# Moving the third feed-forward weight sum from the vector engine to GPSIMD, with the vector-sum semaphore split in two

A Trainium2 kernel in raw Bass, reviewed for correctness before it was run.

## The reference

~~~python
import math
import jax, jax.numpy as jnp
from jax import lax
import numpy as np
D_MODEL = 1024
BATCH = 1
SEQ = 512
DEPTH = 2
CHUNK = 64
N_MIXERS = 4
Q_BLOCK = 128
EPS = 1e-6
NEG_INF = -1e30
CONV_WIDTH = 3
MLA_HEADS = 16
MLA_Q_LORA = 256
MLA_KV_LORA = 256
MLA_NOPE = 64
MLA_ROPE = 32
MLA_V = 64
ROPE_THETA = 10000.0
GMLP_BLOCK = 128
GMLP_HALF = 2 * D_MODEL
GMLP_GROUPS = 8
GMLP_GC = GMLP_HALF // GMLP_GROUPS
SWA_WINDOW = 128
WIN_CHUNKS = SWA_WINDOW // CHUNK
WIN_KEYS = WIN_CHUNKS * CHUNK
SWA_Q_HEADS = 16
SWA_KV_HEADS = 4
SWA_GROUP = SWA_Q_HEADS // SWA_KV_HEADS
SWA_HD = 64
REL_BUCKETS = 32
REL_MAX_DIST = 128
FFN_HIDDEN = ((8 * D_MODEL + 3 * 256 - 1) // (3 * 256)) * 256
kernel_name = "hybrid_chunk_causal_interleaved_trunk"
def n_layers_of(m):
    return len(range(m, DEPTH, N_MIXERS))
def rms_norm(x, g):
    xf = x.astype(jnp.float32)
    y = xf * lax.rsqrt(jnp.mean(xf * xf, axis=-1, keepdims=True) + EPS)
    return (y * g.astype(jnp.float32)).astype(x.dtype)
def layer_norm(x, g, b):
    xf = x.astype(jnp.float32)
    mu = jnp.mean(xf, axis=-1, keepdims=True)
    xc = xf - mu
    y = xc * lax.rsqrt(jnp.mean(xc * xc, axis=-1, keepdims=True) + EPS)
    return (y * g.astype(jnp.float32) + b.astype(jnp.float32)).astype(x.dtype)
def rope_tables(seq, dim):
    inv = ROPE_THETA ** (-jnp.arange(0, dim, 2, dtype=jnp.float32) / dim)
    ang = jnp.arange(seq, dtype=jnp.float32)[:, None] * inv[None, :]
    return jnp.cos(ang), jnp.sin(ang)
def apply_rope(x, cos, sin):
    x1, x2 = jnp.split(x.astype(jnp.float32), 2, axis=-1)
    return jnp.concatenate([x1 * cos - x2 * sin, x2 * cos + x1 * sin], axis=-1).astype(x.dtype)
def t5_bucket(rel):
    half = REL_BUCKETS // 2
    max_exact = half // 2
    ret = jnp.where(rel > 0, half, 0)
    n = jnp.abs(rel)
    nf = jnp.maximum(n, 1).astype(jnp.float32)
    large = max_exact + (jnp.log(nf / max_exact) / math.log(REL_MAX_DIST / max_exact)
                         * (half - max_exact)).astype(jnp.int32)
    large = jnp.minimum(large, half - 1)
    return ret + jnp.where(n < max_exact, n, large)
def short_conv_mixer(h, w_in, conv_w, w_out):
    b_gate, c_gate, xt = jnp.split(h @ w_in, 3, axis=-1)
    z = c_gate * xt
    conv = lax.conv_general_dilated(
        z, conv_w[:, None, :], window_strides=(1,), padding=[(CONV_WIDTH - 1, 0)],
        dimension_numbers=('NWC', 'WIO', 'NWC'), feature_group_count=D_MODEL)
    return (b_gate * conv) @ w_out
def mla_mixer(h, w_dq, q_g, w_uq, w_dkv, kv_g, w_ukv, w_o):
    bsz, s, _ = h.shape
    cq = rms_norm(h @ w_dq, q_g)
    q = (cq @ w_uq).reshape(bsz, s, MLA_HEADS, MLA_NOPE + MLA_ROPE)
    q_nope, q_rope = q[..., :MLA_NOPE], q[..., MLA_NOPE:]
    ckv = h @ w_dkv
    c_kv = rms_norm(ckv[..., :MLA_KV_LORA], kv_g)
    kv = (c_kv @ w_ukv).reshape(bsz, s, MLA_HEADS, MLA_NOPE + MLA_V)
    k_nope, v = kv[..., :MLA_NOPE], kv[..., MLA_NOPE:]
    cos, sin = rope_tables(s, MLA_ROPE)
    q_rope = apply_rope(q_rope, cos[:, None, :], sin[:, None, :])
    k_rope = apply_rope(ckv[..., MLA_KV_LORA:], cos, sin)
    scale = (MLA_NOPE + MLA_ROPE) ** -0.5
    pos = jnp.arange(s)
    outs = []
    for j in range(s // Q_BLOCK):
        q0, q1 = j * Q_BLOCK, (j + 1) * Q_BLOCK
        kend = q1
        logits = (jnp.einsum('bqhd,bkhd->bhqk', q_nope[:, q0:q1], k_nope[:, :kend])
                  + jnp.einsum('bqhr,bkr->bhqk', q_rope[:, q0:q1], k_rope[:, :kend]))
        logits = logits.astype(jnp.float32) * scale
        mask = (pos[None, :kend] // CHUNK) <= (pos[q0:q1, None] // CHUNK)
        logits = jnp.where(mask[None, None], logits, NEG_INF)
        p = jax.nn.softmax(logits, axis=-1).astype(v.dtype)
        outs.append(jnp.einsum('bhqk,bkhd->bqhd', p, v[:, :kend]))
    o = jnp.concatenate(outs, axis=1).reshape(bsz, s, MLA_HEADS * MLA_V)
    return o @ w_o
def gmlp_mixer(h, w_in, ln_g, ln_b, w_s, b_s, w_out):
    bsz, s, _ = h.shape
    uv = jax.nn.gelu(h @ w_in)
    u, v = uv[..., :GMLP_HALF], uv[..., GMLP_HALF:]
    v = layer_norm(v, ln_g, ln_b)
    v = v.reshape(bsz, s // GMLP_BLOCK, GMLP_BLOCK, GMLP_GROUPS, GMLP_GC)
    t = jnp.arange(GMLP_BLOCK)
    mask = (t[None, :] // CHUNK) <= (t[:, None] // CHUNK)
    ws = jnp.where(mask[None], w_s, jnp.zeros_like(w_s))
    z = jnp.einsum('gts,bnsgc->bntgc', ws, v) + b_s.T[None, None, :, :, None]
    return (u * z.reshape(bsz, s, GMLP_HALF)) @ w_out
def window_keys(t):
    nc = t.shape[1]
    tp = jnp.concatenate([jnp.zeros_like(t[:, :WIN_CHUNKS - 1]), t], axis=1)
    return jnp.concatenate([tp[:, w:w + nc] for w in range(WIN_CHUNKS)], axis=2)
def swa_sink_mixer(h, w_qkv, sinks, w_o, rel_bias):
    bsz, s, _ = h.shape
    nc = s // CHUNK
    qkv = h @ w_qkv
    qw, kvw = SWA_Q_HEADS * SWA_HD, SWA_KV_HEADS * SWA_HD
    q = qkv[..., :qw].reshape(bsz, nc, CHUNK, SWA_KV_HEADS, SWA_GROUP, SWA_HD)
    k = qkv[..., qw:qw + kvw].reshape(bsz, nc, CHUNK, SWA_KV_HEADS, SWA_HD)
    v = qkv[..., qw + kvw:].reshape(bsz, nc, CHUNK, SWA_KV_HEADS, SWA_HD)
    kw, vw = window_keys(k), window_keys(v)
    logits = jnp.einsum('bcqhgd,bckhd->bchgqk', q, kw).astype(jnp.float32) * SWA_HD ** -0.5
    qi = jnp.arange(CHUNK)
    kj = jnp.arange(WIN_KEYS)
    rel = kj[None, :] - (WIN_CHUNKS - 1) * CHUNK - qi[:, None]
    bias = rel_bias[t5_bucket(rel)].astype(jnp.float32)
    bias = bias.transpose(2, 0, 1).reshape(SWA_KV_HEADS, SWA_GROUP, CHUNK, WIN_KEYS)
    logits = logits + bias[None, None]
    key_chunk = jnp.arange(nc)[:, None] - (WIN_CHUNKS - 1) + kj[None, :] // CHUNK
    valid = key_chunk >= 0
    logits = jnp.where(valid[None, :, None, None, None, :], logits, NEG_INF)
    sink = jnp.broadcast_to(
        sinks.astype(jnp.float32).reshape(SWA_KV_HEADS, SWA_GROUP)[None, None, :, :, None, None],
        logits.shape[:-1] + (1,))
    p = jax.nn.softmax(jnp.concatenate([logits, sink], axis=-1), axis=-1)[..., :-1]
    o = jnp.einsum('bchgqk,bckhd->bcqhgd', p.astype(vw.dtype), vw)
    return o.reshape(bsz, s, qw) @ w_o
def swiglu_ffn(h, w_gate, w_up, w_down):
    return (jax.nn.silu(h @ w_gate) * (h @ w_up)) @ w_down
def setup_inputs(seed: int = 0) -> dict:
    key = jax.random.key(seed)
    ks = iter(jax.random.split(key, 40))
    f32 = jnp.float32
    def w(shape, fan_in):
        return jax.random.normal(next(ks), shape, f32) * fan_in ** -0.5
    def gain(shape):
        return 1.0 + 0.05 * jax.random.normal(next(ks), shape, f32)
    na, nb, ncm, nd = (n_layers_of(m) for m in range(N_MIXERS))
    d = D_MODEL
    return {
        "x": jax.random.normal(next(ks), (BATCH, SEQ, d), f32),
        "norm_mix_g": gain((DEPTH, d)),
        "norm_ffn_g": gain((DEPTH, d)),
        "ffn_w_gate": w((DEPTH, d, FFN_HIDDEN), d),
        "ffn_w_up": w((DEPTH, d, FFN_HIDDEN), d),
        "ffn_w_down": w((DEPTH, FFN_HIDDEN, d), FFN_HIDDEN),
        "final_norm_g": gain((d,)),
        "rel_bias": 0.5 * jax.random.normal(next(ks), (REL_BUCKETS, SWA_Q_HEADS), f32),
        "conv_w_in": w((na, d, 3 * d), d),
        "conv_w": w((na, CONV_WIDTH, d), CONV_WIDTH),
        "conv_w_out": w((na, d, d), d),
        "mla_w_dq": w((nb, d, MLA_Q_LORA), d),
        "mla_q_norm_g": gain((nb, MLA_Q_LORA)),
        "mla_w_uq": w((nb, MLA_Q_LORA, MLA_HEADS * (MLA_NOPE + MLA_ROPE)), MLA_Q_LORA),
        "mla_w_dkv": w((nb, d, MLA_KV_LORA + MLA_ROPE), d),
        "mla_kv_norm_g": gain((nb, MLA_KV_LORA)),
        "mla_w_ukv": w((nb, MLA_KV_LORA, MLA_HEADS * (MLA_NOPE + MLA_V)), MLA_KV_LORA),
        "mla_w_o": w((nb, MLA_HEADS * MLA_V, d), MLA_HEADS * MLA_V),
        "gmlp_w_in": w((ncm, d, 2 * GMLP_HALF), d),
        "gmlp_ln_g": gain((ncm, GMLP_HALF)),
        "gmlp_ln_b": 0.02 * jax.random.normal(next(ks), (ncm, GMLP_HALF), f32),
        "gmlp_w_s": w((ncm, GMLP_GROUPS, GMLP_BLOCK, GMLP_BLOCK), GMLP_BLOCK),
        "gmlp_b_s": gain((ncm, GMLP_GROUPS, GMLP_BLOCK)),
        "gmlp_w_out": w((ncm, GMLP_HALF, d), GMLP_HALF),
        "swa_w_qkv": w((nd, d, (SWA_Q_HEADS + 2 * SWA_KV_HEADS) * SWA_HD), d),
        "swa_sinks": jax.random.normal(next(ks), (nd, SWA_Q_HEADS), f32),
        "swa_w_o": w((nd, SWA_Q_HEADS * SWA_HD, d), SWA_Q_HEADS * SWA_HD),
    }
def reference(x, norm_mix_g, norm_ffn_g, ffn_w_gate, ffn_w_up, ffn_w_down, final_norm_g,
              rel_bias, conv_w_in, conv_w, conv_w_out, mla_w_dq, mla_q_norm_g, mla_w_uq,
              mla_w_dkv, mla_kv_norm_g, mla_w_ukv, mla_w_o, gmlp_w_in, gmlp_ln_g, gmlp_ln_b,
              gmlp_w_s, gmlp_b_s, gmlp_w_out, swa_w_qkv, swa_sinks, swa_w_o):
    for i in range(DEPTH):
        m, j = i % N_MIXERS, i // N_MIXERS
        h = rms_norm(x, norm_mix_g[i])
        if m == 0:
            y = short_conv_mixer(h, conv_w_in[j], conv_w[j], conv_w_out[j])
        elif m == 1:
            y = mla_mixer(h, mla_w_dq[j], mla_q_norm_g[j], mla_w_uq[j], mla_w_dkv[j],
                          mla_kv_norm_g[j], mla_w_ukv[j], mla_w_o[j])
        elif m == 2:
            y = gmlp_mixer(h, gmlp_w_in[j], gmlp_ln_g[j], gmlp_ln_b[j], gmlp_w_s[j],
                           gmlp_b_s[j], gmlp_w_out[j])
        else:
            y = swa_sink_mixer(h, swa_w_qkv[j], swa_sinks[j], swa_w_o[j], rel_bias)
        x = x + y
        h = rms_norm(x, norm_ffn_g[i])
        x = x + swiglu_ffn(h, ffn_w_gate[i], ffn_w_up[i], ffn_w_down[i])
    return rms_norm(x, final_norm_g)
_drawn_inputs = setup_inputs
def setup_inputs(seed=0):
    import zlib
    import numpy as np
    out = dict(_drawn_inputs(seed))
    spreads = {}
    factors = {'mla_q_norm_g': 8.0, 'mla_kv_norm_g': 8.0}
    for name, (base, spread) in spreads.items():
        noise = np.random.default_rng([zlib.crc32(name.encode()), seed]).standard_normal(out[name].shape)
        drawn = base * np.exp(spread * noise) if base else spread * noise
        out[name] = __import__('jax').numpy.asarray(drawn.astype(out[name].dtype))
    for name, factor in factors.items():
        out[name] = (out[name] * factor).astype(out[name].dtype)
    return out
~~~

## The kernel before

This version passed the check below.

Parts that the change does not touch are left out, as marked.

~~~python
from contextlib import ExitStack
import concourse.bass as bass
from concourse import mybir
F32 = mybir.dt.float32
F32R = mybir.dt.float32r
ACT = mybir.ActivationFunctionType
ALU = mybir.AluOpType
ds = bass.ds
P = 128
EPS = 1e-6
X_BANK, X_BANKS = 3, 4
STAT_BANK = 7
OPS = 7
X_OF = [0, 1, 2, 3, 5, 4, 6]
def make_plan():
    shape = {
        "conv_in": (3, 8, [0, 1, 2], 3, [0, 1, 2]),
        "conv_out": (4, 2, [0, 1, 2, 3], 4, [0, 1, 2, 3]),
        "latent": (5, 1, [0, 1, 2, 3, 0], 5, [0, 1, 2, 3, 4]),
        "kv_up": (4, 1, [2, 3, 0, 1], 0, []),
        "q_up": (4, 1, [2, 3, 0, 1], 0, []),
        "mla_out": (4, 2, [0, 1, 2, 3], 4, [0, 1, 2, 3]),
# ... lines 23 to 51 left out
def trunk_kernel(nc, w, consts, out):
    x_dram = w["x"].rearrange("b s d -> (b s) d")
    out_dram = out.rearrange("b s d -> (b s) d")
    S, D = x_dram.shape
    F = w["ffn_w_gate"].shape[2]
    DC = D // P
    FC = F // P
    TB = S // P
    HEADS, NOPE, ROPE, VD = 16, 64, 32, 64
    QK = NOPE + ROPE
    HALF = ROPE // 2
    LORA = w["mla_w_dq"].shape[2]
    LC = LORA // P
    SCALE = float(QK) ** -0.5
    PAIRS = HEADS // 2
    GROUP = 4
    GROUPS = HEADS // GROUP
# ... lines 69 to 77 left out
    G_ROWS = at
    L_OFF = [P * j * (j + 1) // 2 for j in range(TB)]
    L_COLS = L_OFF[-1] + TB * P
    PT_OFF = {0: 0, 1: 512, 3: 896, 2: 1024}
    with ExitStack() as ctx:
        cursor = [0]
        ARENA = 207 * 1024
        arena = ctx.enter_context(nc.sbuf_tensor("arena", [P, ARENA // 4], F32))
        base = nc.sbuf_base - ARENA
        def place(name, dims, dt, offset=None):
            size = 4
            for n in dims[1:]:
# ... lines 90 to 115 left out
        _, TMP, TMP_END = place("tmp_region", [P, 3848], F32)
# ... lines 117 to 121 left out
        N = S // 2
# ... lines 123 to 150 left out
        LAT = DC
        FREE_HI, FREE_LO = HID + (LAT + 2 * LC) * S * 4, HL + (LAT + 2 * LC) * S * 4
# ... lines 153 to 174 left out
        KP = FC // 2
        UNITS = [(0, 2), (2, 2), (4, 2), (6, 2), (8, 2), (10, 1)]
        GROUPS_K = [(0, 4), (4, 4), (8, 3)]
        GROUP_UNITS = (2, 4, 6)
# ... lines 179 to 198 left out
        ps = ctx.enter_context(nc.psum_tensor("ps", [P, 8, 512], F32))
        def sem(name):
            return ctx.enter_context(nc.semaphore(name))
# ... lines 202 to 211 left out
        sum_hi_done, sum_lo_done = sem("sum_hi_done"), sem("sum_lo_done")
        stat_done, root_done, inv_done = sem("stat_done"), sem("root_done"), sem("inv_done")
        conv_step, y_new, y_hi, y_lo = sem("conv_step"), sem("y_new"), sem("y_hi"), sem("y_lo")
        inv_spread, inv_picked, gain_row_in = sem("inv_spread"), sem("inv_picked"), sem("gain_row_in")
        chain_in = [sem(f"chain_in{j}") for j in range(3)]
        side_in = [sem(f"side_in{j}") for j in range(3)]
        own_in = [sem(f"own_in{j}") for j in range(3)]
        chain_added = [sem(f"chain_added{j}") for j in range(3)]
        side_added = [sem(f"side_added{j}") for j in range(3)]
        dw_hi, dw_lo, dw_used = sem("dw_hi"), sem("dw_lo"), sem("dw_used")
        dx_sum, dx_hi, dx_lo = sem("dx_sum"), sem("dx_hi"), sem("dx_lo")
        h_turned, h_copied, tile_done = sem("h_turned"), sem("h_copied"), sem("tile_done")
        added, squared, part_done, gained_done = sem("added"), sem("squared"), sem("part_done"), sem("gained_done")
        root_of, inv_of = sem("root_of"), sem("inv_of")
        h_new, back_turned, back_squared = sem("h_new"), sem("back_turned"), sem("back_squared")
        x_back = sem("x_back")
        xg_new, t_new, x_op_split, x_op_done = sem("xg_new"), sem("t_new"), sem("x_op_split"), sem("x_op_done")
        pair_in = [sem("pair_in_gate"), sem("pair_in_up")]
        sum_done, sum_ve, op_hi, op_lo, op_used = sem("sum_done"), sem("sum_ve"), sem("op_hi"), sem("op_lo"), sem("op_used")
        s1_done, s1_read, w_u3_done, c12_done = sem("s1_done"), sem("s1_read"), sem("w_u3_done"), sem("c12_done")
        c11_done, u2_done, u2_full = sem("c11_done"), sem("u2_done"), sem("u2_full")
        set_read, gate_new, act_done, res_new = sem("set_read"), sem("gate_new"), sem("act_done"), sem("res_new")
        rope_step, k_rope_done = sem("rope_step"), sem("k_rope_done")
        lat_sq, lat_added, ms_done, lat_scaled = sem("lat_sq"), sem("lat_added"), sem("ms_done"), sem("lat_scaled")
        log_done, lat_eps_done = sem("log_done"), sem("lat_eps_done")
        lat_hi, lat_lo = sem("lat_hi"), sem("lat_lo")
        k_prod, k_out, v_prod, v_out = sem("k_prod"), sem("k_out"), sem("v_prod"), sem("v_out")
        k_rope_in, q_tables_in = sem("k_rope_in"), sem("q_tables_in")
        q_prod, q_nope, q_rot = sem("q_prod"), sem("q_nope"), sem("q_rot")
        q_rope_in = [sem(f"q_rope_in{pair}") for pair in range(PAIRS)]
        s_prod, s_read, exp_done = sem("s_prod"), sem("s_read"), sem("exp_done")
        rec_done, p_ready, p_turned = sem("rec_done"), sem("p_ready"), sem("p_turned")
        pt_front, pt_back, pv_done = sem("pt_front"), sem("pt_back"), sem("pv_done")
        o_hi, o_lo = sem("o_hi"), sem("o_lo")
        inv_ready = sem("inv_ready")
        stored = sem("stored")
        out_final = [sem("out_final_ve"), sem("out_final_sc")]
# ... lines 249 to 265 left out
        EVERY = (0, 1)
# ... lines 267 to 270 left out
        BACK, BACK_BANK = [4, 5, 6, 7, 0, 1, 2, 3], [2, 3, 4, 5, 6, 7, 2, 3]
        PRODUCTS = [
# ... lines 273 to 280 left out
        LAST_P = OPS - 1
        UNIT_ORDER = list(range(42))
        UNIT_NO = {n: i + 1 for i, n in enumerate(UNIT_ORDER)}
# ... lines 284 to 297 left out
        W_NS, USED_NS, SUM_NS, X_NS = 42, 41, 12, 21
# ... lines 299 to 328 left out
        def down_w_lo(eng, l, n):
            pos, u = divmod(n, 6)
            eng.wait_ge(dw_hi, W_NS * l + UNIT_NO[n])
            nc.vector.tensor_tensor(w_slot(n, 1), w_buffer(PRODUCTS[pos][1], u), w_slot(n, 0).bitcast(F32),
                                    ALU.subtract).then_inc(dw_lo, 1)
        def down_x_sum(eng, l, pos, g):
            if PRODUCTS[pos][0] != "sum":
                return
            if pos == 1:
                eng.wait_ge(op_used, 2 * OPS * PAIRS_F * (l + 1))
                eng.wait_ge(h_new, PAIRS_F * l + sum(GROUPS_K[g]))
                a, b, op = hid_block("A21", g), hid_block("A22", g), ALU.subtract
# ... lines 341 to 346 left out
        def down_x_hi(eng, l, pos, g):
            if pos == 0:
                eng.wait_ge(h_new, PAIRS_F * l + sum(GROUPS_K[g]))
                if g == 2:
                    eng.wait_ge(op_used, 2 * OPS * PAIRS_F * (l + 1))
            elif PRODUCTS[pos][0] == "sum":
                eng.wait_ge(dx_sum, SUM_NS * l + 3 * (pos - 1) + g + 1)
# ... lines 354 to 356 left out
        def down_x_lo(eng, l, pos, g):
            eng.wait_ge(dx_hi, X_NS * l + 3 * pos + g + 1)
            nc.vector.tensor_tensor(x_slot(g)[:, 1], x_source(pos, g), x_slot(g)[:, 0].bitcast(F32),
                                    ALU.subtract).then_inc(dx_lo, 1)
        def source(name, i, u):
            if name == "conv_in":
# ... lines 363 to 428 left out
        def prepare(eng, make, name, i, u):
# ... lines 430 to 435 left out
            make(eng, name, i + ahead // ub, ahead % ub)
        def product(acc, wh, wl, xh, xl, first, last):
            nc.tensor.matmul(acc, wh, xh, start=first, stop=False)
            nc.tensor.matmul(acc, wh, xl, start=False, stop=False)
            return nc.tensor.matmul(acc, wl, xh, start=False, stop=last)
        def tile_wait(eng, name, i, t):
# ... lines 442 to 446 left out
            else:
                wait(eng, tile_free, i * tb + (plan["prev_tile"][T0[name] + tb + t] - tb + 1))
        def chunk_products(name, i, u, ks, ready, ready0, bank=None):
            pe = nc.tensor
            v, s, _, _ = unit_numbers(name, i, u)
# ... lines 452 to 469 left out
        early, late, every = list(range(DC - 1)), [DC - 1], list(range(DC))
        def first_two(name, ready, ready0, norm=None):
            chunk_products(name, 0, 0, early, ready, ready0)
            at = 4 if norm == 2 else 2
# ... lines 474 to 479 left out
        X_POOL = DC - 3
        def squares_before(n):
            return (0, X_POOL, X_POOL + DC, X_POOL + 2 * DC, X_POOL + 3 * DC)[n]
        ROOT = {0: 0, 1: 1, 2: 2, 3: 5, 4: 6}
        SQ_NEW = [X_POOL, X_POOL + DC - 1]
# ... lines 485 to 503 left out
        Q_BANK = [6, 7, 3, 6, 7, 3, 6, 7, 6, 7, 6, 7]
# ... lines 505 to 508 left out
        PAIRS_F = FC // 2
        def group_no(l, i, par):
            return i * 2 + (2 * PAIRS_F * l + par)
        def op_no(l, i, par, p):
            return i * (2 * OPS) + (2 * OPS * PAIRS_F * l + OPS * par + p)
        def after(l, i, par):
            if par == 0:
                return l, i, 1
            return l, i + 1, 0
        def blocks(par):
            even, odd = pair_raw[:, par, 0:DC:2, :], pair_raw[:, par, 1:DC:2, :]
            return {"A11": even[:, :, P:2 * P], "A12": odd[:, :, P:2 * P],
                    "A21": even[:, :, 0:P], "A22": odd[:, :, 0:P]}
        def wide(part, n):
            return part[:, n, :].rearrange("p (c m) -> p c m", m=P)
        def part_of(par, part):
            b = blocks(par)
            if part == 0:
                return slice(0, 1), b["A11"].unsqueeze(1)
            if part == 1:
                return slice(1, 4), w_sum[:, 0:3, :].rearrange("p n (c m) -> p n c m", m=P)
            if part == 2:
                return slice(5, 6), w_sum[:, 3:4, :].rearrange("p n (c m) -> p n c m", m=P)
            return slice(4, 7, 2), pair_raw[:, par, 1:DC:2, :].rearrange("p c (n m) -> p n c m", m=P)[:, ::-1]
        PART_SIZE, PART_DONE, USED_BEFORE = [1, 3, 1, 2], [1, 4, 5, 7], [1, 4, 6, 7]
        READY = [1, 4, 4, 4, 7, 5, 7]
        def four(part):
            return part.rearrange("p n (c m) -> p n c m", m=P)
        def make_op_hi(eng, l, i, par, part):
            if part in (0, 3):
                wait(eng, pair_in[par], i * 16 + 16 * (PAIRS_F * l + 1))
            else:
                wait(eng, sum_done, i * 4 + (4 * PAIRS_F * l + 2 * par + 2))
                wait(eng, sum_ve, i * 4 + (4 * PAIRS_F * l + 2 * par + part))
            slots, src = part_of(par, part)
            nc.scalar.activation(four(op_w_hi[:, slots, :]), src, ACT.Copy).then_inc(op_hi, PART_SIZE[part])
        def make_op_lo(eng, l, i, par, part):
            wait(eng, op_hi, op_no(l, i, par, 0) + PART_DONE[part])
            slots, src = part_of(par, part)
            nc.vector.tensor_tensor(four(op_w_lo[:, slots, :]), src, four(op_w_hi[:, slots, :]).bitcast(F32),
                                    ALU.subtract).then_inc(op_lo, PART_SIZE[part])
        block = ctx.enter_context(nc.Block())
        @block.sync
        def _(sp):
            def load_x(c):
                n = D // 4
                sp.dma_start(x_nat[:, :, c * n:(c + 1) * n],
                             x_dram.rearrange("(t p) d -> p t d", p=P)[:, :, c * n:(c + 1) * n]).then_inc(x_in[c], 16)
            sp.dma_start(ident, consts[:, 0:P]).then_inc(ident_in, 16)
            load_x(0)
            load_unit(sp, "conv_in", 0, 0)
            load_x(1)
# ... lines 561 to 563 left out
            def load_group(l, i, par):
                if isinstance(i, int):
                    sp.wait_ge(w_lo, U0[("conv_out", "mla_out")[l]] + 6 + 2 * par)
                else:
                    wait_apart(sp, op_lo, op_no(l, i, par, 0) - OPS)
                m = (gates, ups)[par][l]
                sp.dma_start(pair_raw[:, par, :, :], m[:, :, ds(i * (2 * P), 2 * P)]).then_inc(pair_in[par], 16)
            def load_down(l):
                for u in range(6):
                    if u % 2 == 0:
                        sp.wait_ge(op_lo, op_no(l, PAIRS_F - 1, 1, 0) + (0, OPS, OPS)[u // 2])
                    sp.dma_start(w_buffer("chain", u), down_rows(l, u, 0, 0)).then_inc(chain_in[u // 2], 16)
                sp.wait_ge(op_used, 2 * OPS * PAIRS_F * (l + 1))
                for u in range(6):
                    if u % 2 == 0:
# ... lines 579 to 624 left out
            sp.wait_ge(stored, 16 * TB)
        def latents(pool):
            pool.wait_ge(tile_done, 2)
            pool.dma_start(mask[:, :], consts[:, P:P + S]).then_inc(tables_in, 16)
            for n, table in enumerate((k_own, k_other)):
                pool.dma_start(table[:, :], consts[:, P + (n + 3) * S:P + (n + 4) * S]).then_inc(tables_in, 16)
            for n, table in enumerate((q_cos, q_sin)):
                pool.dma_start(table[:, :], consts[:, P + (n + 1) * S:P + (n + 2) * S]).then_inc(q_tables_in, 16)
        @block.gpsimd
        def _(pool):
            nc.gpsimd.memset(mean[:, :], 1.0 / D).then_inc(mean_set, 1)
            nc.gpsimd.memset(small[:, :], EPS).then_inc(mean_set, 1)
            nc.gpsimd.memset(z[:, 0:2], 0.0).then_inc(z_pad, 1)
            def load_gains(row, g):
                n = g.shape[0]
                pool.dma_start(gain_rows[row:row + n, :], g).then_inc(gain_in, 16)
            load_gains(rows["ffn0"], w["norm_ffn_g"].rearrange("l (r c) -> (l r) c", c=P))
            load_gains(rows["final"], w["final_norm_g"].rearrange("(r c) -> r c", c=P))
# ... lines 643 to 645 left out
            def add_square(m):
                pool.wait_ge(x_copied, m + 1)
                wait(pool, sq_added, m)
                nc.gpsimd.tensor_tensor(sq[:, :], xT[:, m, :], xT[:, m, :], ALU.mult).then_inc(sq_new, 1)
                pool.wait_ge(sq_new, m + 1)
                pool.wait_ge(sq_zero, 1)
                nc.gpsimd.tensor_tensor(sq_sum[:, :], sq_sum[:, :], sq[:, :], ALU.add).then_inc(sq_added, 1)
            def weight_sums(l, i, par):
                b = blocks(par)
                done = i * 4 + (4 * PAIRS_F * l + 2 * par)
                free = op_no(l, i, par, 0) - OPS
                wait(pool, pair_in[par], i * 16 + 16 * (PAIRS_F * l + 1))
                if not isinstance(free, int) or free >= 0:
                    wait(pool, op_lo, free + 4)
                    wait(pool, sum_done, done)
                nc.gpsimd.tensor_tensor(wide(w_sum, 0), b["A21"], b["A22"], ALU.add).then_inc(sum_done, 1)
                if not isinstance(free, int) or free >= 0:
                    wait(pool, op_lo, free + 4)
                    wait(pool, sum_ve, done)
                wait(pool, sum_done, done + 1)
                nc.gpsimd.tensor_tensor(wide(w_sum, 1), wide(w_sum, 0), b["A11"], ALU.subtract).then_inc(sum_done, 1)
            def ffn(l):
                with pool.Fori(1, PAIRS_F) as i:
                    for par in range(2):
                        weight_sums(l, i, par)
            nc.gpsimd.memset(sq_sum[:, :], 0.0).then_inc(sq_zero, 1)
            for m in range(X_POOL):
                add_square(m)
            def normalise(hd):
                par = hd % 2
                for n, js in enumerate(((3, 1), (2, 0))):
                    pool.wait_ge(rec_done, 2 * hd + n + 1)
                    for j in js:
                        blk = prob[:, par, L_OFF[j]:L_OFF[j] + (j + 1) * P]
                        ins = nc.gpsimd.tensor_scalar(blk, blk, rec[:, par, j:j + 1], 1.0, ALU.mult, ALU.mult)
                ins.then_inc(p_ready, 1)
            def o_weights_lo(u):
                v, s, _, _ = unit_numbers("mla_out", 0, u)
                pool.wait_ge(w_hi, v + 1)
                if u == 0:
                    pool.wait_ge(w_lo, v)
                nc.gpsimd.tensor_tensor(wgt_lo[:, s, :], raw[:, s, :], wgt_hi[:, s, :].bitcast(F32),
                                        ALU.subtract).then_inc(w_lo, 1)
            def down_sums(l):
                for pos, buffer, odd, half in ((1, "chain", 0, 1), (2, "chain", 1, 1), (4, "side", 0, 1), (6, "chain", 1, 0)):
# ... lines 691 to 693 left out
                    for u in range(6):
                        pool.wait_ge(dw_lo, W_NS * l + UNIT_NO[6 * (2 if pos == 6 else pos - 1) + u])
                        pool.dma_start(w_buffer(buffer, u), down_rows(l, u, odd, half), accum_op=ALU.add
                                       ).then_inc({"chain": chain_added, "side": side_added}[buffer][u // 2], 16)
# ... lines 698 to 709 left out
        def _(sc):
# ... lines 711 to 764 left out
            conv_body(DC - 1)
            def x_op_hi_of(l, c, step, first, last):
                sc.wait_ge(t_new, DC * 2 * l + 4 * c + (1, 3, 4)[step])
                nc.scalar.activation(x_op_hi[:, c, first:last, :], stage[:, first + 1:last + 1, :],
# ... lines 769 to 796 left out
            def ffn(l, n_root):
                def copy_u2(g, op0, bank):
                    wait(sc, op_used, op0 + 3)
                    wait(sc, w_u3_done, g)
                    nc.scalar.activation(u2, ps[:, bank, 0:N], ACT.Copy).then_inc(u2_done, 1)
                def group(i, par, first=False):
                    g, op0 = group_no(l, i, par), op_no(l, i, par, 0)
                    nxt = after(l, i, par)
                    wait(sc, op_used, op0 + 1)
                    wait(sc, s1_read, g)
                    if first and par:
# ... lines 808 to 814 left out
                    for part in range(1, 4):
                        wait(sc, op_used, op0 + USED_BEFORE[part])
                        make_op_hi(sc, *nxt, part)
                        if par and part == 1:
                            wait(sc, gate_new, i + (PAIRS_F * l + 1))
                            nc.scalar.activation(gate, gate, ACT.Silu).then_inc(act_done, 1)
                def down_group():
                    i = PAIRS_F - 1
                    g, op0 = group_no(l, i, 1), op_no(l, i, 1, 0)
                    sc.wait_ge(op_used, op0 + 1)
                    sc.wait_ge(s1_read, g)
                    nc.scalar.activation(s1[:, :], ps[:, 4, 0:N], ACT.Copy).then_inc(s1_done, 1)
                    sc.wait_ge(op_used, op0 + 2)
                    down_w_hi(sc, l, 0)
                    down_x_hi(sc, l, 0, 0)
# ... lines 830 to 832 left out
                    down_x_hi(sc, l, 0, 1)
                    sc.wait_ge(op_used, op0 + 4)
                    down_w_hi(sc, l, 1)
                    sc.wait_ge(op_used, op0 + 6)
                    down_w_hi(sc, l, 2)
                    sc.wait_ge(op_used, op0 + OPS)
                    sc.wait_ge(c11_done, g + 1)
                    down_w_hi(sc, l, 3)
# ... lines 841 to 1031 left out
        def _(ve):
# ... lines 1033 to 1037 left out
            for m in range(DC):
                ve.wait_ge(x_hi, m + 1)
                nc.vector.scalar_tensor_tensor(xg_lo[:, m, :], ps[:, X_BANK + m % X_BANKS, :],
                                               gain[:, rows["mix0"] + m:rows["mix0"] + m + 1],
                                               xg_hi[:, m, :].bitcast(F32), ALU.mult, ALU.subtract).then_inc(x_lo, 1)
                if m in (0, 3):
                    u = m // 3
                    ve.wait_ge(front_hi, u + 1)
                    nc.vector.tensor_tensor(wgt_lo[:, u, 0:512], raw[:, u, 0:512], wgt_hi[:, u, 0:512].bitcast(F32),
                                            ALU.subtract).then_inc(front_lo, 1)
                    ve.wait_ge(w_hi, u + 1)
                    nc.vector.tensor_tensor(wgt_lo[:, u, 512:1024], raw[:, u, 512:1024],
                                            wgt_hi[:, u, 512:1024].bitcast(F32), ALU.subtract).then_inc(w_lo, 1)
                elif m == 6:
                    unit_lo(ve, *plan["home"][2])
# ... lines 1053 to 1064 left out
            ve.wait_ge(sq_rest, 3)
            nc.vector.tensor_tensor(sum_lo[:, :], c_r[:, :], sum_hi[:, :].bitcast(F32), ALU.subtract).then_inc(sum_lo_done, 1)
            ve.wait_ge(z_pad, 1)
            ve.wait_ge(gain_ready, 2)
            ve.wait_ge(inv_ready, 1)
            ve.wait_ge(sum_lo_done, 1)
            def conv_body(i, first=False, bank=0):
# ... lines 1072 to 1096 left out
                nc.vector.tensor_tensor(chunk(hid_lo, i), y[:, :], chunk(hid_hi, i).bitcast(F32),
                                        ALU.subtract).then_inc(y_lo, 1)
                if not first:
                    prepare(ve, unit_lo, "conv_in", i, 2)
            conv_body(0, first=True)
            conv_body(1, bank=X_BANK)
            with ve.Fori(2, DC - 1) as i:
                conv_body(i)
            conv_body(DC - 1)
            def first_sums(l):
                b = blocks(1)
                done = 4 * PAIRS_F * l + 2
                ve.wait_ge(pair_in[1], 16 * (PAIRS_F * l + 1))
                ve.wait_ge(op_lo, op_no(l, 0, 1, 0) - OPS + 4)
                ve.wait_ge(sum_done, done)
                nc.vector.tensor_tensor(wide(w_sum, 0), b["A21"], b["A22"], ALU.add).then_inc(sum_done, 1)
                third_sum(l, 0, 1)
                ve.wait_ge(sum_done, done + 1)
                nc.vector.tensor_tensor(wide(w_sum, 1), wide(w_sum, 0), b["A11"], ALU.subtract).then_inc(sum_done, 1)
            def third_sum(l, i, par):
                b = blocks(par)
                wait(ve, pair_in[par], i * 16 + 16 * (PAIRS_F * l + 1))
                wait(ve, op_lo, op_no(l, i, par, 0) - OPS + 4)
                nc.vector.tensor_tensor(wide(w_sum, 2), b["A11"], b["A21"], ALU.subtract).then_inc(sum_ve, 1)
            def fourth_sum(l, i, par):
                wait(ve, sum_done, i * 4 + (4 * PAIRS_F * l + 2 * par + 2))
                wait(ve, op_lo, op_no(l, i, par, 0) - OPS + 5)
                nc.vector.tensor_tensor(wide(w_sum, 3), blocks(par)["A12"], wide(w_sum, 1), ALU.subtract).then_inc(sum_ve, 1)
            def residual(m, bank, used):
                wait(ve, w_used, used)
                nc.vector.tensor_tensor(chunk(xT, m), ps[:, bank, :], chunk(xT, m), ALU.add).then_inc(tile_free, 1)
            def x_op_lo_of(l, c, step, first, last):
                ve.wait_ge(x_op_split, 12 * l + 3 * c + step + 1)
                nc.vector.tensor_tensor(x_op_lo[:, c, first:last, :], stage[:, first + 1:last + 1, :],
                                        x_op_hi[:, c, first:last, :].bitcast(F32), ALU.subtract).then_inc(x_op_done, 1)
            def out_body(name, i):
                l = int(name == "mla_out")
                for u in range(4):
                    m = 4 * i + u
                    c = m // 2
                    t0 = DC * 2 * l + 4 * c
                    def weights(m):
                        if 0 <= m < 4:
                            unit_lo(ve, name, 1, m)
                        elif m >= 4:
                            make_op_lo(ve, l, 0, 0, m - 4)
# ... lines 1143 to 1151 left out
                    if m % 2 == 0:
                        nc.vector.tensor_tensor(stage[:, 2, :], stage[:, 0, :], stage[:, 1, :],
                                                ALU.subtract).then_inc(t_new, 1)
                        if m == 4:
                            third_sum(l, 0, 0)
# ... lines 1157 to 1159 left out
                    else:
                        ve.wait_ge(t_new, t0 + 1)
                        nc.vector.tensor_tensor(stage[:, 3, :], stage[:, 5, :], stage[:, 2, :],
                                                ALU.subtract).then_inc(t_new, 1)
                        nc.vector.tensor_tensor(stage[:, 4, :], stage[:, 5, :], stage[:, 0, :],
                                                ALU.subtract).then_inc(t_new, 1)
                        ve.wait_ge(t_new, t0 + 2)
                        nc.vector.tensor_tensor(stage[:, 7, :], stage[:, 6, :], stage[:, 3, :],
                                                ALU.subtract).then_inc(t_new, 1)
                        x_op_lo_of(l, c, 1, 2, 4)
                        add_square()
                        x_op_lo_of(l, c, 2, 4, 7)
                        if m == DC - 1:
                            weights(m)
            out_body("conv_out", 0)
            out_body("conv_out", 1)
            def ffn(l, n_inv):
                def group(i, par, first=False, last=False):
                    g, op0 = group_no(l, i, par), op_no(l, i, par, 0)
                    nxt = None if last and par else after(l, i, par)
                    then = None if last else after(*nxt)
                    b0 = 4 * par
                    pair = hid[:, ds(i * 2, 2), :].rearrange("p a (h n) -> p (a h) n", h=2)
                    to = pair if par else gate
                    def weights(part):
                        if nxt is not None:
                            make_op_lo(ve, *nxt, part)
                        else:
                            down_w_lo(ve, l, part)
                    early = first and par == 0
                    if early:
                        first_sums(l)
                    weights(0)
                    if nxt is not None:
                        fourth_sum(*nxt)
                    else:
                        down_x_lo(ve, l, 0, 0)
                    wait(ve, op_used, op0 + 5)
                    wait(ve, s1_done, g + 1)
                    if not par:
# ... lines 1200 to 1213 left out
                        wait(ve, u2_full, g - 2 * l)
                    nc.vector.tensor_tensor(w_u3[:, :, :], ps[:, b0 + 2, :].rearrange("p (h n) -> p h n", h=2),
                                            u2.unsqueeze(1).broadcast_to([P, 2, N]), ALU.add).then_inc(w_u3_done, 1)
                    if nxt is None:
                        down_x_lo(ve, l, 0, 1)
                    else:
                        weights(2)
                    wait(ve, op_used, op0 + 7)
                    wait(ve, w_u3_done, g + 1)
                    if early:
                        ve.wait_ge(s1_read, g + 1)
                    wait(ve, c11_done, g + 1)
                    nc.vector.tensor_tensor(to[:, 2, :], ps[:, b0 + 3, N:S], w_u3[:, 0, :], ALU.add).then_inc(c12_done, 1)
                    nc.vector.tensor_tensor(to[:, 0:2, :], ps[:, b0 + 2:b0 + 4, 0:N],
                                            w_u3[:, 1, :].unsqueeze(1).broadcast_to([P, 2, N]),
                                            ALU.add).then_inc(set_read, 1)
                    if nxt is not None:
                        weights(3)
                    if then is not None:
                        third_sum(*then)
                    if first and par == 0:
                        ve.wait_ge(inv_ready, n_inv + 1)
                    wait(ve, c12_done, g + 1)
                    wait(ve, set_read, g + 1)
                    if par:
                        wait(ve, act_done, i + (PAIRS_F * l + 1))
                        nc.vector.tensor_tensor(pair, pair, gate, ALU.mult).then_inc(h_new, 1)
                    else:
                        wide_gate = gate.rearrange("p (a h) n -> p a (h n)", a=2)
                        nc.vector.tensor_tensor(wide_gate, wide_gate, inv[:, :].unsqueeze(1).broadcast_to([P, 2, S]),
                                                ALU.mult).then_inc(gate_new, 1)
                for par in range(2):
                    group(0, par, first=True)
                with ve.Fori(1, PAIRS_F - 1) as i:
                    for par in range(2):
                        group(i, par)
                for par in range(2):
                    group(PAIRS_F - 1, par, last=True)
# ... lines 1252 to 1272 left out
            def down(l):
# ... lines 1274 to 1281 left out
                ve.wait_ge(inv_picked, 2 * l + 1)
                nc.vector.tensor_scalar(minus_inv, inv_col, -1.0, None, ALU.mult).then_inc(inv_picked, 1)
                for n in UNIT_ORDER[4:]:
                    pos, r = divmod(n, 6)
# ... lines 1286 to 1308 left out
            def back_lo(i):
                m = BACK[i]
                ve.wait_ge(x_hi, DC + i + 1)
                nc.vector.scalar_tensor_tensor(xg_lo[:, m, :], xT[:, m, :],
                                               gain[:, rows["mix1"] + m:rows["mix1"] + m + 1],
                                               xm_hi[:, m, :].bitcast(F32), ALU.mult, ALU.subtract).then_inc(x_lo, 1)
            ffn(0, 1)
            down(0)
# ... lines 1317 to 1354 left out
            def latent_lo(k, g):
                c_ = (c_kv, c_q)[k]
                for c in range(LC):
                    n = LC * k + c
                    ve.wait_ge(lat_hi, n + 1)
                    nc.vector.scalar_tensor_tensor(hid_lo[:, LAT + n, :], c_[:, c, :],
                                                   gain[:, rows[g] + c:rows[g] + c + 1],
                                                   hid_hi[:, LAT + n, :].bitcast(F32), ALU.mult,
                                                   ALU.subtract).then_inc(lat_lo, 1)
            unit_lo(ve, "latent", 0, 3)
            ve.wait_ge(sq_added, squares_before(3))
            ve.wait_ge(sum_hi_done, 2)
            nc.vector.tensor_tensor(sum_lo[:, :], sq_sum[:, :], sum_hi[:, :].bitcast(F32), ALU.subtract).then_inc(sum_lo_done, 1)
            ve.wait_ge(stat_done, 3)
            nc.vector.tensor_scalar(lat_eps[:, :], ps[:, STAT_BANK, :], EPS, EPS, ALU.add, ALU.mult).then_inc(lat_eps_done, 1)
# ... lines 1370 to 1403 left out
            nc.vector.tensor_tensor(lat_sum_lo[:, :], lat_square[:, 0, :], lat_sum_hi[:, :].bitcast(F32),
                                    ALU.subtract).then_inc(sum_lo_done, 1)
            prepare(ve, unit_lo, "latent", 0, LC + 2)
            latent_mean(1)
# ... lines 1408 to 1430 left out
            def row_low(hd, ns=(0, 1, 2, 3)):
# ... lines 1432 to 1434 left out
                for n in ns:
                    j = (3, 1, 2, 0)[n]
                    W = (j + 1) * P
# ... lines 1438 to 1461 left out
            def head_out(pair):
                ve.wait_ge(o_hi, pair + 1)
                nc.vector.tensor_tensor(hid_lo[:, pair, :], ps[:, 6 + pair % 2, :], hid_hi[:, pair, :].bitcast(F32),
                                        ALU.subtract).then_inc(o_lo, 1)
            rotate(0)
            rotate(1)
# ... lines 1468 to 1520 left out
        def _(pe):
# ... lines 1522 to 1543 left out
            keep_warm(3)
            def wide_phase(name, ready, ready0, norm=None):
                first_two(name, ready, ready0, norm)
                for u in range(2, shape[name][0]):
# ... lines 1548 to 1609 left out
            wide_phase("conv_out", y_lo, 0)
            def seven_product(l, i, par, p, ks, first=False, last=False):
                bank, half = ((0, 0), (2, 0), (1, 1) if first else (0, 0), (2, 1), (1, 0), (3, 1), (3, 0))[p]
                g = group_no(l, i, par)
                if ks[0] == 0:
                    wait(pe, op_lo, op_no(l, i, par, 0) + READY[p])
                    if p == 0:
                        wait(pe, set_read, g - 1)
# ... lines 1618 to 1621 left out
                if p == 4 and not first:
# ... lines 1623 to 1626 left out
                    for k in ks:
                        ins = nc.tensor.matmul(acc, op_w_lo[:, p, k * P:(k + 1) * P], x_op_hi[:, k, x, :],
                                               start=False, stop=k == DC // 2 - 1)
                    ins.then_inc(op_used, 1)
                    return
                if p == 2 and last:
                    for k in ks:
# ... lines 1634 to 1636 left out
                        ins = nc.tensor.matmul(acc, op_w_lo[:, p, k * P:(k + 1) * P], x_op_hi[:, k, x, :], start=False,
                                               stop=k == DC // 2 - 1, skip_group_check=True)
                    ins.then_inc(op_used, 1)
                    return
                if p == 2 and not first:
# ... lines 1642 to 1645 left out
                    for k in ks:
                        ins = nc.tensor.matmul(acc, op_w_lo[:, p, k * P:(k + 1) * P], x_op_hi[:, k, x, :], start=False,
                                               stop=k == DC // 2 - 1, skip_group_check=True)
                    ins.then_inc(op_used, 1)
                    return
                for k in ks:
# ... lines 1652 to 1656 left out
                if ks[-1] == DC // 2 - 1:
                    ins.then_inc(op_used, 1)
            def seven_phase(l, norm):
                tile0 = T0[("conv_out", "mla_out")[l]] + 4
# ... lines 1661 to 1828 left out
            def logits(hd):
# ... lines 1830 to 1832 left out
                for n, js in enumerate(((3,), (1,), (2, 0))):
                    if hd:
                        pe.wait_ge(s_read, 3 * (hd - 1) + n + 1)
                    for j in js:
                        W = (j + 1) * P
# ... lines 1838 to 1956 left out
_INS = ["x", "norm_mix_g", "norm_ffn_g", "ffn_w_gate", "ffn_w_up", "ffn_w_down", "final_norm_g", "conv_w_in",
# ... lines 1958 to 1973 left out
def kernel(**inputs):
# ... lines 1975 to 1979 left out
    for name in _INS:
        a = np.ascontiguousarray(inputs[name])
        arrays[f"in_{name}"] = a
        args[name] = nc.dram_tensor(f"in_{name}", a.shape, mybir.dt.from_np(a.dtype), kind="ExternalInput").ap()
# ... lines 1984 to 1986 left out
    consts = nc.dram_tensor("constants", table.shape, F32, kind="ExternalInput").ap()
    out = nc.dram_tensor("out", shape, F32, kind="ExternalOutput").ap()
# ... lines 1989 to 1992 left out
~~~

## The change

The seven-product feed-forward scheme needs four weight sums per group. For i = 1..10 GPSIMD made the first two and the vector engine the third and fourth. This version makes the third sum, A11 - A21, on GPSIMD at the end of `weight_sums` and drops it from the vector engine's group loop, which shortens the vector engine's work per group. The shared counter `sum_ve` becomes `sum_third` and `sum_fourth`, so each consumer waits for exactly the sum it reads.

~~~diff
--- before.py
+++ after.py
@@ -226,9 +226,10 @@
         h_new, back_turned, back_squared = sem("h_new"), sem("back_turned"), sem("back_squared")
         x_back = sem("x_back")
         xg_new, t_new, x_op_split, x_op_done = sem("xg_new"), sem("t_new"), sem("x_op_split"), sem("x_op_done")
         pair_in = [sem("pair_in_gate"), sem("pair_in_up")]
-        sum_done, sum_ve, op_hi, op_lo, op_used = sem("sum_done"), sem("sum_ve"), sem("op_hi"), sem("op_lo"), sem("op_used")
+        sum_done, sum_third, sum_fourth = sem("sum_done"), sem("sum_third"), sem("sum_fourth")
+        op_hi, op_lo, op_used = sem("op_hi"), sem("op_lo"), sem("op_used")
         s1_done, s1_read, w_u3_done, c12_done = sem("s1_done"), sem("s1_read"), sem("w_u3_done"), sem("c12_done")
         c11_done, u2_done, u2_full = sem("c11_done"), sem("u2_done"), sem("u2_full")
         set_read, gate_new, act_done, res_new = sem("set_read"), sem("gate_new"), sem("act_done"), sem("res_new")
         rope_step, k_rope_done = sem("rope_step"), sem("k_rope_done")
@@ -538,9 +539,9 @@
             if part in (0, 3):
                 wait(eng, pair_in[par], i * 16 + 16 * (PAIRS_F * l + 1))
             else:
                 wait(eng, sum_done, i * 4 + (4 * PAIRS_F * l + 2 * par + 2))
-                wait(eng, sum_ve, i * 4 + (4 * PAIRS_F * l + 2 * par + part))
+                wait(eng, sum_third if part == 1 else sum_fourth, group_no(l, i, par) + 1)
             slots, src = part_of(par, part)
             nc.scalar.activation(four(op_w_hi[:, slots, :]), src, ACT.Copy).then_inc(op_hi, PART_SIZE[part])
         def make_op_lo(eng, l, i, par, part):
             wait(eng, op_hi, op_no(l, i, par, 0) + PART_DONE[part])
@@ -660,11 +661,12 @@
                     wait(pool, sum_done, done)
                 nc.gpsimd.tensor_tensor(wide(w_sum, 0), b["A21"], b["A22"], ALU.add).then_inc(sum_done, 1)
                 if not isinstance(free, int) or free >= 0:
                     wait(pool, op_lo, free + 4)
-                    wait(pool, sum_ve, done)
+                    wait(pool, sum_fourth, group_no(l, i, par))
                 wait(pool, sum_done, done + 1)
                 nc.gpsimd.tensor_tensor(wide(w_sum, 1), wide(w_sum, 0), b["A11"], ALU.subtract).then_inc(sum_done, 1)
+                nc.gpsimd.tensor_tensor(wide(w_sum, 2), b["A11"], b["A21"], ALU.subtract).then_inc(sum_third, 1)
             def ffn(l):
                 with pool.Fori(1, PAIRS_F) as i:
                     for par in range(2):
                         weight_sums(l, i, par)
@@ -1116,13 +1118,13 @@
             def third_sum(l, i, par):
                 b = blocks(par)
                 wait(ve, pair_in[par], i * 16 + 16 * (PAIRS_F * l + 1))
                 wait(ve, op_lo, op_no(l, i, par, 0) - OPS + 4)
-                nc.vector.tensor_tensor(wide(w_sum, 2), b["A11"], b["A21"], ALU.subtract).then_inc(sum_ve, 1)
+                nc.vector.tensor_tensor(wide(w_sum, 2), b["A11"], b["A21"], ALU.subtract).then_inc(sum_third, 1)
             def fourth_sum(l, i, par):
                 wait(ve, sum_done, i * 4 + (4 * PAIRS_F * l + 2 * par + 2))
                 wait(ve, op_lo, op_no(l, i, par, 0) - OPS + 5)
-                nc.vector.tensor_tensor(wide(w_sum, 3), blocks(par)["A12"], wide(w_sum, 1), ALU.subtract).then_inc(sum_ve, 1)
+                nc.vector.tensor_tensor(wide(w_sum, 3), blocks(par)["A12"], wide(w_sum, 1), ALU.subtract).then_inc(sum_fourth, 1)
             def residual(m, bank, used):
                 wait(ve, w_used, used)
                 nc.vector.tensor_tensor(chunk(xT, m), ps[:, bank, :], chunk(xT, m), ALU.add).then_inc(tile_free, 1)
             def x_op_lo_of(l, c, step, first, last):
@@ -1176,9 +1178,8 @@
             def ffn(l, n_inv):
                 def group(i, par, first=False, last=False):
                     g, op0 = group_no(l, i, par), op_no(l, i, par, 0)
                     nxt = None if last and par else after(l, i, par)
-                    then = None if last else after(*nxt)
                     b0 = 4 * par
                     pair = hid[:, ds(i * 2, 2), :].rearrange("p a (h n) -> p (a h) n", h=2)
                     to = pair if par else gate
                     def weights(part):
@@ -1228,10 +1229,8 @@
                                             w_u3[:, 1, :].unsqueeze(1).broadcast_to([P, 2, N]),
                                             ALU.add).then_inc(set_read, 1)
                     if nxt is not None:
                         weights(3)
-                    if then is not None:
-                        third_sum(*then)
                     if first and par == 0:
                         ve.wait_ge(inv_ready, n_inv + 1)
                     wait(ve, c12_done, g + 1)
                     wait(ve, set_read, g + 1)
~~~

## The check

The check is the build for the chip, then a run in the instruction-level simulator with its race detector on. The run must end, and the outputs must be finite and agree with the reference within bounds. The ways it can end:

A. it passes
B. a data race: two accesses to the same memory (SBUF, PSUM or DRAM) that nothing orders, a PSUM bank conflict among them
C. a semaphore race: a wait that different increments can meet, or an increment or clear that is not ordered with a wait and can change what the wait sees
D. deadlock or hang: instructions wait on each other for ever, whether the build finds the cycle, the simulator stops, or the run times out
E. NaN or inf turns up in an output or on the way
F. wrong values: finite, but they differ from the reference by more than the check allows
G. a read of memory that was never written or still holds another tile's data, or an access out of bounds
H. the build refuses the kernel: no space, an operand or instruction that the hardware rules do not allow, or a check of the builder such as low-precision accumulation
I. the chip stops the program with an error

## The review, before the run

**Sizes.** FFN_HIDDEN is 2816, so FC = 22 and PAIRS_F = 11. Each layer has 22 groups, and `group_no` runs 0..21 and then 22..43. The new waits expect one `sum_third` and one `sum_fourth` per group.

**Slot `w_sum[:, 2]` in steady state.** For i = 1..10, GPSIMD writes it after `wait(pool, op_lo, free + 4)`. That covers the previous group's part 1 low split, and so its high split too. The scalar engine then reads after `sum_third >= group_no + 1`. Safe.

**`pair_raw` reuse.** The new GPSIMD read of A11 and A21 leads through `sum_third`, part 1 high and part 1 low to the `op_lo` wait in `load_group`. Safe.

**`w_sum[:, 1]` reuse.** `wait(pool, sum_fourth, group_no(l, i, par))` means all earlier groups' fourth sums are done. Only the vector engine raises `sum_fourth`, once per group. Safe.

**Hand-over of `sum_third` between engines.** The third sum of (l,0,1) comes from the vector engine through `first_sums`. The GPSIMD one of (l,1,0) follows it through `op_lo`. Across layers, the vector engine waits for `op_lo >= 151`, which already needs layer 0's last third sum. Safe.

**Deadlock.** The moved instruction adds no wait and follows one that already had to run. Its consumer waits for nothing later. Safe.

**Shapes, dtype, space.** The operands are those of the old vector instruction, all fp32 in SBUF, which GPSIMD may access. One more semaphore is used. Safe.

**Group (l, 0, 0), the least trusted place.** Scalar part 1 of this group needs `sum_done >= 44*l + 2`, so some engine must make sums 0 and 1 for it.
- The loop `pool.Fori(1, PAIRS_F)` starts at i = 1.
- `first_sums` handles only `blocks(1)`, and itself waits for the two earlier increments.
- The only other shown producer is `weight_sums`. Its guard `if not isinstance(free, int) or free >= 0` makes sense only for a call with a plain integer i. `free` is negative only for (0,0,0), where it is -7.

GPSIMD's main program must therefore call `weight_sums(l, 0, 0)` outside `ffn`, in lines not shown.

After the change that call also writes `w_sum[:, 2]` and raises `sum_third`. The vector engine still does the same work in `out_body`: `if m == 4: third_sum(l, 0, 0)`. The diff removes only the `then` call, which covered i = 1..10.

For (0,0,0) the GPSIMD write waits in `weight_sums` only for `pair_in[0]` and for GPSIMD's own first `sum_done` increment. The vector write waits for `pair_in[0]` and for `op_lo` at -3, which is no wait. Neither waits for the other.

The scalar engine cannot supply an order either. In the version before, scalar part 1 itself waited for the vector third sum, so nothing ahead of that vector instruction can depend on part 1. As the Trainium skill's architecture page says, engines run in parallel and synchronise only through semaphores. Two engines therefore write the same bytes unordered. The values agree, but a race detector still objects. Scalar part 1 may also be released by the first write and read while the second lands.

**Count afterwards.** `sum_third` gets two increments for group 0, so it runs one ahead. Part 1 of each later group N then finds `sum_third >= N + 1` already met by group N - 1. For i = 1..10 only `sum_done` holds it back, and GPSIMD raises that before its third sum, so the scalar read races the write there too. The value 1 can also be reached by either engine's increment. The conflicting write executes before its own increment, so the memory report should come first.

**Numerics.** The arithmetic is unchanged. If the integer call did not make the third sum, every ordering above would close and the kernel would pass.

A 0.13, B 0.62, C 0.17, D 0.02, E 0.01, F 0.03, G 0.01, H 0.01, I 0.00

Forecast: B

## The result

The version failed with a data race.

~~~text
RaceCondition: Single-core race (core 0)
WRITE(w_sum_77) without proper synchronization with prior op WRITE(w_sum_77) which is Pool instruction #27, but this WRITE is only synchronized with Pool instructions through #24.
Prior Instruction I-450 :  PL TensorTensor out=[dt.float32@w_sum_77_set+1024:[[2048, 128], [1, 512]]] in=[dt.float32@pair_raw_74_set+128:[[4096, 128], [512, 4], [1, 128]], dt.float32@pair_raw_74_set:[[4096, 128], [512, 4], [1, 128]]] op=AluOpType.subtract  update:S[sum_third]++1
Current Instruction I-2421 : DVE TensorTensor wait:S[pair_in_gate]>=16 out=[dt.float32@w_sum_77_set+1024:[[2048, 128], [1, 512]]] in=[dt.float32@pair_raw_74_set+128:[[4096, 128], [512, 4], [1, 128]], dt.float32@pair_raw_74_set:[[4096, 128], [512, 4], [1, 128]]] op=AluOpType.subtract  update:S[sum_third]++1
~~~

## The repair

A later version passed the same check. Against the failing version:

~~~diff
--- before.py
+++ after.py
@@ -659,19 +659,20 @@
                 if not isinstance(free, int) or free >= 0:
                     wait(pool, op_lo, free + 4)
                     wait(pool, sum_done, done)
                 nc.gpsimd.tensor_tensor(wide(w_sum, 0), b["A21"], b["A22"], ALU.add).then_inc(sum_done, 1)
                 if not isinstance(free, int) or free >= 0:
                     wait(pool, op_lo, free + 4)
                     wait(pool, sum_fourth, group_no(l, i, par))
                 wait(pool, sum_done, done + 1)
                 nc.gpsimd.tensor_tensor(wide(w_sum, 1), wide(w_sum, 0), b["A11"], ALU.subtract).then_inc(sum_done, 1)
-                nc.gpsimd.tensor_tensor(wide(w_sum, 2), b["A11"], b["A21"], ALU.subtract).then_inc(sum_third, 1)
+                if not isinstance(i, int):
+                    nc.gpsimd.tensor_tensor(wide(w_sum, 2), b["A11"], b["A21"], ALU.subtract).then_inc(sum_third, 1)
             def ffn(l):
                 with pool.Fori(1, PAIRS_F) as i:
                     for par in range(2):
                         weight_sums(l, i, par)
             nc.gpsimd.memset(sq_sum[:, :], 0.0).then_inc(sq_zero, 1)
             for m in range(X_POOL):
                 add_square(m)
             def normalise(hd):
                 par = hd % 2
@@ -1113,18 +1114,20 @@
                 ve.wait_ge(sum_done, done)
                 nc.vector.tensor_tensor(wide(w_sum, 0), b["A21"], b["A22"], ALU.add).then_inc(sum_done, 1)
                 third_sum(l, 0, 1)
                 ve.wait_ge(sum_done, done + 1)
                 nc.vector.tensor_tensor(wide(w_sum, 1), wide(w_sum, 0), b["A11"], ALU.subtract).then_inc(sum_done, 1)
             def third_sum(l, i, par):
                 b = blocks(par)
                 wait(ve, pair_in[par], i * 16 + 16 * (PAIRS_F * l + 1))
                 wait(ve, op_lo, op_no(l, i, par, 0) - OPS + 4)
+                if l or par:
+                    wait(ve, sum_third, group_no(l, i, par))
                 nc.vector.tensor_tensor(wide(w_sum, 2), b["A11"], b["A21"], ALU.subtract).then_inc(sum_third, 1)
             def fourth_sum(l, i, par):
                 wait(ve, sum_done, i * 4 + (4 * PAIRS_F * l + 2 * par + 2))
                 wait(ve, op_lo, op_no(l, i, par, 0) - OPS + 5)
                 nc.vector.tensor_tensor(wide(w_sum, 3), blocks(par)["A12"], wide(w_sum, 1), ALU.subtract).then_inc(sum_fourth, 1)
             def residual(m, bank, used):
                 wait(ve, w_used, used)
                 nc.vector.tensor_tensor(chunk(xT, m), ps[:, bank, :], chunk(xT, m), ALU.add).then_inc(tile_free, 1)
             def x_op_lo_of(l, c, step, first, last):
~~~

## Which parts matter

Each of these was run through the same check:

- only the part of the repair at lines 668 to 668 (from `nc.gpsimd.tensor_tensor(wide(w_sum, 2), b["A11"], b["A21"], ALU.subtra`) of the failing version: passed the check
- only the part of the repair at lines 1122 to 1122 (from `nc.vector.tensor_tensor(wide(w_sum, 2), b["A11"], b["A21"], ALU.subtra`) of the failing version: failed with a data race, as before

## Why

**The fault.** The new GPSIMD line was put at the end of `weight_sums`:

`nc.gpsimd.tensor_tensor(wide(w_sum, 2), b["A11"], b["A21"], ALU.subtract).then_inc(sum_third, 1)`

That body serves more than the loop `with pool.Fori(1, PAIRS_F) as i:`. A call with a plain integer `i` also makes sums 0 and 1 of the first group of a layer. On the vector engine the change removed only `third_sum(*then)`. In the before version that call covered i = 1 to 10, because `group(0, 0)` has `nxt` = (l, 0, 1) and `then` = (l, 1, 0). The third sum of (l, 0, 0) comes from `if m == 4:` / `third_sum(l, 0, 0)` in `out_body`, and it stayed. The first group's third sum is therefore made twice.

**How the message comes about.** Both printed instructions write `w_sum_77_set+1024`. Slots are 512 elements wide, so this is slot 2. Both read `pair_raw_74_set+128` and `pair_raw_74_set`, which are A11 and A21 of par 0.

The vector instruction waits for `S[pair_in_gate]>=16`. In `third_sum` that is `i * 16 + 16 * (PAIRS_F * l + 1)` with i = 0 and l = 0; layer 1 would give 192. It is thus the call for (0, 0, 0), made when `4 * i + u` is 4 in `out_body("conv_out", 1)`.

The Pool instruction cannot be a loop trip. The first trip, (0, 1, 0), waits for `op_lo` at 14 - 7 + 4 = 11. That count needs low splits which the vector engine makes after this instruction. It is the call for (0, 0, 0).

For (0, 0, 0) the `op_lo` wait of `third_sum` is 0 - 7 + 4 = -3, so it orders nothing. On GPSIMD `free` is -7, so its guarded waits are skipped. Nothing orders the two writes, and the tool reports the vector write as synchronised with Pool only through #24, while the prior write is #27.

**A second effect, not reported.** `sum_third` gets two increments for group 0. From (0, 1, 0) on, part 1 of group N waits for N + 1, a value group N - 1 already leaves. GPSIMD raises the last `sum_done` when sum 1 completes, without waiting for the third sum, so the scalar engine can read slot 2 too early. The run stopped before this could show.

**The repair.** `if not isinstance(i, int):` before the GPSIMD line makes that engine write slot 2 only in loop trips. The first two groups stay with the vector engine. One write and one increment per group remain, so this cures the fault and restores the count. This part alone passed the check.

The vector wait `if l or par:` / `wait(ve, sum_third, group_no(l, i, par))` is not needed here. It is skipped for (0, 0, 0), and alone it failed with a data race, as before. Once the duplicate is gone it repeats an order already present. For (0, 0, 1), `op_lo` at 4 means part 1 of group 0 was split, which needs `sum_third` at 1. For (1, 0, 0), `op_lo` at 151 likewise needs `sum_third` at 22.

**Not settled.** The line that makes the integer call is left out above. Whether layer 1 makes the same call is inferred from its `sum_done` count. Removing `third_sum(l, 0, 0)` from `out_body` instead, so that GPSIMD keeps the first group, was not run.

## On a chip

By the code, the reported pair alone should do little harm, since both engines write the same difference of the same inputs. The extra `sum_third` increment could do real harm: from (0, 1, 0) on, the scalar engine may read slot 2 before GPSIMD has written it, and so split a stale sum. This rests on the code and on the architecture page's statement that engines synchronise only through semaphores; it was not run on a chip.

## The review in hindsight

The review named the place, the two writers and the letter. The deciding step was reading the guard `if not isinstance(free, int) or free >= 0` as proof of an integer call. Since `free` is negative only for (0,0,0), `weight_sums` had to run there too, and `third_sum(l, 0, 0)` in `out_body` was then a duplicate. It also closed off the scalar engine as a source of order. Its prediction that the memory report would come before any semaphore report held.

There is a real flaw. Under "Slot `w_sum[:, 2]` in steady state" and "`pair_raw` reuse" it says "Safe". Both rest on one `sum_third` increment per group, which was assumed before the increments were counted. The later paragraph "Count afterwards" shows two for group 0 and takes the first verdict back without saying so. The second falls with it: `op_lo` no longer proves that GPSIMD has finished reading A11 and A21. So does the cross-layer half of "Hand-over of `sum_third` between engines": with the extra increment, `op_lo` at 151 no longer needs layer 0's last third sum. Counting the calls of `third_sum` and `weight_sums` first would have shown that these lines hold only once the duplicate is gone.

## What to carry to other kernels

When work moves from one engine to another, list every trip the old producer covered and every trip the new one covers, first and last included; each must appear exactly once. A helper shared by a loop and a peeled first call carries an added line into both. A guard that tests whether the index is an integer, or a count that can go negative, is a sign that such a peeled call may exist; look for it. Count the semaphore's increments per group before calling a wait on it safe, because one extra can let later waits pass a group early.
